# A change to a kernel

A Trainium2 kernel in Tile. Each change is traced through the code before it is run; then its result is given, and at the end why.

## The inputs

From the reference program:

~~~python
D_MODEL = 1024
BATCH = 1
SEQ = 1024
DEPTH = 1
CHUNK = 64
Q_BLOCK = 128
D_MIX = D_MODEL
SB_HEADS = 8
SB_HEAD_DIM = 64
DSA_HEADS = 8
DSA_HEAD_DIM = 64
DSA_KV_RANK = 128
IDX_HEADS = 8
IDX_DIM = 64
DSA_MAX_TOPK = 256
D_FF = 4 * D_MODEL
N_BUCKETS = 32
MAX_DISTANCE = 128
EPS = 1e-6
SB_QKV = 3 * SB_HEADS * SB_HEAD_DIM
DSA_Q = DSA_HEADS * DSA_KV_RANK
DSA_KV = DSA_KV_RANK
IDX_Q = IDX_HEADS * IDX_DIM
IDX_K = IDX_DIM
IDX_W = IDX_HEADS
D_IN_PROJ = SB_QKV + DSA_Q + DSA_KV + IDX_Q + IDX_K + IDX_W
SPLITS = [SB_QKV, SB_QKV + DSA_Q, SB_QKV + DSA_Q + DSA_KV,
          SB_QKV + DSA_Q + DSA_KV + IDX_Q, SB_QKV + DSA_Q + DSA_KV + IDX_Q + IDX_K]
kernel_name = "hybrid_stickbreak_dsa_adaln_trunk"
_drawn_inputs = setup_inputs
def setup_inputs(seed: int = 0) -> dict:
    key = jax.random.key(seed)
    ks = jax.random.split(key, 20)
    f32 = jnp.float32
    def nrm(k, shape, scale):
        return jax.random.normal(k, shape, f32) * scale
    def gain(k, shape):
        return 1.0 + 0.02 * jax.random.normal(k, shape, f32)
    return {
        "x": nrm(ks[0], (BATCH, SEQ, D_MODEL), 1.0),
        "c": nrm(ks[1], (BATCH, D_MODEL), 1.0),
        "w_mod": nrm(ks[2], (DEPTH, D_MODEL, 6 * D_MODEL), 0.5 * D_MODEL ** -0.5),
        "b_mod": nrm(ks[3], (DEPTH, 6 * D_MODEL), 0.02),
        "g_attn": gain(ks[4], (DEPTH, D_MODEL)),
        "w_in": nrm(ks[5], (DEPTH, D_MODEL, D_IN_PROJ), D_MODEL ** -0.5),
        "kv_norm_g": gain(ks[6], (DEPTH, DSA_KV_RANK)),
        "w_uv": nrm(ks[7], (DEPTH, DSA_HEADS, DSA_KV_RANK, DSA_HEAD_DIM), DSA_KV_RANK ** -0.5),
        "g_out_a": gain(ks[8], (DEPTH, SB_HEADS * SB_HEAD_DIM)),
        "g_out_b": gain(ks[9], (DEPTH, DSA_HEADS * DSA_HEAD_DIM)),
        "w_out": nrm(ks[10], (DEPTH, D_MIX, D_MODEL), D_MIX ** -0.5),
        "g_mlp": gain(ks[11], (DEPTH, D_MODEL)),
        "w_up": nrm(ks[12], (DEPTH, D_MODEL, D_FF), D_MODEL ** -0.5),
        "w_down": nrm(ks[13], (DEPTH, D_FF, D_MODEL), D_FF ** -0.5),
        "rel_bias": nrm(ks[14], (N_BUCKETS, DSA_HEADS), 0.2),
        "g_final": gain(ks[15], (D_MODEL,)),
    }
def setup_inputs(seed=0):
    import zlib
    import numpy as np
    out = dict(_drawn_inputs(seed))
    spreads = {}
    factors = {'g_attn': 5.461,
     'kv_norm_g': 8.0,
     'g_out_a': 8.0,
     'g_out_b': 8.0,
     'g_mlp': 6.756,
     'rel_bias': 5.292,
     'g_final': 2.839}
    for name, (base, spread) in spreads.items():
        noise = np.random.default_rng([zlib.crc32(name.encode()), seed]).standard_normal(out[name].shape)
        drawn = base * np.exp(spread * noise) if base else spread * noise
        out[name] = __import__('jax').numpy.asarray(drawn.astype(out[name].dtype))
    for name, factor in factors.items():
        out[name] = (out[name] * factor).astype(out[name].dtype)
    return out
~~~

## The kernel

This version passes the check below.

~~~python
from contextlib import ExitStack
import concourse.bass as bass
import concourse.tile as tile
from concourse import mybir
from concourse.masks import make_identity
from concourse._compat import with_exitstack
F32 = mybir.dt.float32
F32R = mybir.dt.float32r
BF16 = mybir.dt.bfloat16
I32 = mybir.dt.int32
AF = mybir.ActivationFunctionType
OP = mybir.AluOpType
PSUM = bass.MemoryType.PSUM
DRAM = bass.MemoryType.DRAM
P = 128
S = 1024
D = 1024
KT = 8
HD = 64
NB = 8
DFF = 4096
TOPK = 256
EPS = 1e-6
NEG = -1e30
LOW = -3e38
C_Q, C_K, C_V, C_DQ, C_KV, C_IQ, C_IK = 0, 512, 1024, 1536, 2560, 2688, 3200
FFG = 4
DBG = {}
@with_exitstack
def tile_trunk(ctx: ExitStack, tc: tile.TileContext, x, w_mod, w_in, w_uv, w_out, w_up, w_down,
               rel_bias, onehot, cT, b_modT, b_mod, g_attnT, g_mlpT, g_oT, kv_gT, g_final, out):
    nc = tc.nc
    V, A, G, T, SY = nc.vector, nc.scalar, nc.gpsimd, nc.tensor, nc.sync
    def dbg(name, ap):
        if name in DBG:
            SY.dma_start(DBG[name], ap)
    cp = ctx.enter_context(tc.tile_pool(name="const", bufs=1))
    hp = ctx.enter_context(tc.tile_pool(name="hpool", bufs=32))
    wp = ctx.enter_context(tc.tile_pool(name="wpool", bufs=2))
    dp = ctx.enter_context(tc.tile_pool(name="dram", bufs=1, space=DRAM))
    ident = cp.tile([P, P], F32, name="ident")
    make_identity(nc, ident)
    identb = cp.tile([P, P], BF16, name="identb")
    V.tensor_copy(identb, ident)
    ones = cp.tile([P, P], F32, name="ones")
    V.memset(ones, 1.0)
    mhalf = cp.tile([P, 1], F32, name="mhalf")
    V.memset(mhalf, -0.5)
    causal = cp.tile([P, P], BF16, name="causal")
    G.memset(causal, 0.0)
    G.affine_select(out=causal, in_=causal, compare_op=OP.is_gt, fill=NEG, base=0,
                    pattern=[[-1, P]], channel_multiplier=1)
    chunkm = cp.tile([P, P], BF16, name="chunkm")
    V.memset(chunkm, 0.0)
    V.memset(chunkm[0:64, 64:128], NEG)
    modT = cp.tile([P, 48], F32, name="modT")
    bmT = cp.tile([P, 48], F32, name="bmT")
    SY.dma_start(bmT, b_modT)
    gaT = cp.tile([P, 8], F32, name="gaT")
    SY.dma_start(gaT, g_attnT)
    gmT = cp.tile([P, 8], F32, name="gmT")
    SY.dma_start(gmT, g_mlpT)
    goT = cp.tile([P, 8], F32, name="goT")
    SY.dma_start(goT, g_oT)
    kvg = cp.tile([P, 1], F32, name="kvg")
    SY.dma_start(kvg, kv_gT)
    c_sb = cp.tile([P, 8], F32, name="c_sb")
    SY.dma_start(c_sb, cT)
    c_act = cp.tile([P, 8], F32, name="c_act")
    A.activation(c_act, c_sb, AF.Sigmoid)
    V.tensor_tensor(c_act, c_act, c_sb, op=OP.mult)
    def rstd(dst, ss, n):
        G.tensor_scalar(dst, ss, 1.0 / n, EPS, op0=OP.mult, op1=OP.add)
        G.tensor_tensor(dst, dst, mhalf[:, 0:1], op=OP.pow)
    def split(hi, lo, src, hi_eng=None, lo_eng=None):
        if hi_eng is V:
            V.tensor_copy(hi, src)
        else:
            A.activation(hi, src, AF.Copy)
        (lo_eng or V).tensor_tensor(lo, src, hi.bitcast(F32), op=OP.subtract)
    def mm3(ps, ah, al, bh, bl, start, stop):
        T.matmul(ps, ah, bh, start=start, stop=False)
        T.matmul(ps, ah, bl, start=False, stop=False)
        T.matmul(ps, al, bh, start=False, stop=stop)
    scr = {n: dp.tile([P, S], F32, name=f"o_{n}") for n in range(8)}
    biasd = dp.tile([8, 384], F32, name="biasd")
    hTh, hTl = {}, {}
    with ExitStack() as pctx:
        bp = pctx.enter_context(tc.tile_pool(name="bpool", bufs=1))
        pp = pctx.enter_context(tc.tile_pool(name="psb", bufs=1, space=PSUM))
        def ztile(name):
            return pp.tile([P, S], F32, tag="z", bufs=2, name=name)
        def pjtile(name):
            return pp.tile([P, 512], F32, tag="pj", bufs=1, name=name)
        def trtile(name):
            return pp.tile([P, 512], F32, tag="tr", bufs=2, name=name)
        def avtile(name):
            return pp.tile([P, 512], F32, tag="av", bufs=1, name=name)
        xnT = {}
        for hf in range(2):
            xs = []
            for t4 in range(4):
                tt = hf * 4 + t4
                xt = bp.tile([P, D], F32, tag="wk", bufs=4, name=f"x{tt}")
                SY.dma_start(xt, x[tt * P:(tt + 1) * P, :])
                st = bp.tile([P, 2], F32, tag="st", bufs=4, name=f"xst{tt}")
                jk = bp.tile([P, D], BF16, tag="jk", bufs=1, name=f"xjk{tt}")
                A.activation(jk, xt, AF.Square, accum_out=st[:, 0:1])
                rstd(st[:, 1:2], st[:, 0:1], D)
                V.tensor_scalar(xt, xt, st[:, 1:2], None, op0=OP.mult)
                xs.append(xt)
            for kt in range(KT):
                ps = trtile(f"xT{hf}_{kt}")
                for t4 in range(4):
                    T.transpose(ps[:, t4 * P:(t4 + 1) * P], xs[t4][:, kt * P:(kt + 1) * P], ident)
                if hf == 0:
                    xnT[kt] = bp.tile([P, S], F32, tag="qk" if kt < 6 else "kl", bufs=6 if kt < 6 else 2,
                                      name=f"xnT{kt}")
                A.activation(xnT[kt][:, hf * 512:(hf + 1) * 512], ps, AF.Copy)
        wm = w_mod.rearrange("(kt p) n -> p kt n", p=P)
        def mod_cols(ct, eng):
            raw = wp.tile([P, KT, P], F32, tag="wr", bufs=2, name=f"wm{ct}")
            eng.dma_start(raw, wm[:, :, ct * P:(ct + 1) * P])
            return raw
        A1 = cp.tile([P, 8], F32, name="A1")
        for kt in range(KT):
            for ct in (kt, 8 + kt):
                raw = mod_cols(ct, SY)
                ps = avtile(f"pm{ct}")
                for k in range(KT):
                    T.matmul(ps[:, 0:1], raw[:, k, :], c_act[:, k:k + 1], start=k == 0, stop=k == KT - 1)
                V.tensor_tensor(modT[:, ct:ct + 1], ps[:, 0:1], bmT[:, ct:ct + 1], op=OP.add)
            V.scalar_tensor_tensor(A1[:, kt:kt + 1], modT[:, 8 + kt:9 + kt], 1.0, gaT[:, kt:kt + 1],
                                   op0=OP.add, op1=OP.mult)
            for hf in range(2):
                hTh[kt, hf] = hp.tile([P, 512], F32R, tag="h", name=f"hh{kt}_{hf}")
                hTl[kt, hf] = hp.tile([P, 512], F32R, tag="h", name=f"hl{kt}_{hf}")
                src = xnT[kt][:, hf * 512:(hf + 1) * 512]
                A.activation(hTh[kt, hf], src, AF.Identity, bias=modT[:, kt:kt + 1], scale=A1[:, kt:kt + 1])
                V.tensor_scalar(src, src, A1[:, kt:kt + 1], modT[:, kt:kt + 1], op0=OP.mult, op1=OP.add)
                V.tensor_tensor(hTl[kt, hf], src, hTh[kt, hf].bitcast(F32), op=OP.subtract)
        dbg("hTh0", hTh[0, 0].bitcast(F32))
        wi = w_in.rearrange("(kt p) n -> p kt n", p=P)
        def wsplit(src, name, m=P):
            raw = wp.tile([P, KT, P], F32, tag="wr", bufs=2, name=f"wr{name}")
            SY.dma_start(raw[:, :, :m], src)
            hi = wp.tile([P, KT, P], F32R, tag="ws", bufs=4, name=f"wh{name}")
            lo = wp.tile([P, KT, P], F32R, tag="ws", bufs=4, name=f"wl{name}")
            split(hi[:, :, :m], lo[:, :, :m], raw[:, :, :m], A, G)
            return hi, lo
        def proj(ps, w, hf, m=P, c0=0, c1=512):
            hi, lo = w
            for kt in range(KT):
                mm3(ps, hi[:, kt, :m], lo[:, kt, :m], hTh[kt, hf][:, c0:c1], hTl[kt, hf][:, c0:c1],
                    kt == 0, kt == KT - 1)
        w = wsplit(wi[:, :, C_IK:C_IK + 72], "ik", 72)
        ikd = bp.tile([P, S], F32R, tag="qk", bufs=6, name="ikd")
        ikl = bp.tile([P, S], F32R, tag="kl", bufs=2, name="ikl")
        iwT = bp.tile([72, S], F32, tag="qk", bufs=6, name="iwT")
        for hf in range(2):
            cs = slice(hf * 512, hf * 512 + 512)
            ps = pjtile(f"ik{hf}")
            proj(ps[:72], w, hf, 72)
            A.activation(ikd[0:64, cs], ps[0:64], AF.Copy)
            A.activation(ikd[64:128, cs], ps[0:64], AF.Copy)
            A.activation(iwT[64:72, cs], ps[64:72], AF.Copy)
            V.tensor_tensor(ikl[0:64, cs], ps[0:64], ikd[0:64, cs].bitcast(F32), op=OP.subtract)
            V.tensor_tensor(ikl[64:128, cs], ps[0:64], ikd[0:64, cs].bitcast(F32), op=OP.subtract)
        iw = cp.tile([P, NB, 8], F32, name="iw")
        ps = avtile("iwps")
        for b in range(2, NB):
            T.transpose(ps[:, b * 8:b * 8 + 8], iwT[64:72, b * P:(b + 1) * P], ident[64:72, 64:72])
        V.tensor_scalar(iw[:, 2:, :], ps[:, 16:64].rearrange("p (b j) -> p b j", j=8), 8.0 ** -0.5, None, op0=OP.mult)
        widths = {b: P * (b + 1) for b in range(NB)}
        sc = {b: bp.tile([P, widths[b]], F32, name=f"sc{b}") for b in range(2, NB)}
        def stack_q(ps, cs, te, to):
            A.activation(te[0:64, cs], ps[0:64], AF.Copy)
            A.activation(to[64:128, cs], ps[64:128], AF.Copy)
            V.tensor_tensor(te[64:128, cs], ps[0:64], te[0:64, cs].bitcast(F32), op=OP.subtract)
            V.tensor_tensor(to[0:64, cs], ps[64:128], to[64:128, cs].bitcast(F32), op=OP.subtract)
        def qk2(ps, qs, kd, kl, par, qc, n, last):
            r = slice(64 * par, 64 * par + 64)
            for c0 in range(0, n, 512):
                c1 = min(n, c0 + 512)
                T.matmul(ps[:, c0:c1], qs[:, qc], kd[:, c0:c1], start=True, stop=False)
                T.matmul(ps[:, c0:c1], qs[r, qc], kl[r, c0:c1], start=False, stop=last and True)
        for t in range(4):
            w = wsplit(wi[:, :, C_IQ + t * P:C_IQ + (t + 1) * P], f"iq{t}")
            te = bp.tile([P, S], F32R, tag="qk", bufs=6, name=f"iqe{t}")
            to = bp.tile([P, S], F32R, tag="qk", bufs=6, name=f"iqo{t}")
            for hf, c0 in ((0, 256), (1, 0)):
                ps = pjtile(f"iq{t}_{hf}")
                proj(ps[:, c0:512], w, hf, P, c0, 512)
                stack_q(ps[:, c0:512], slice(hf * 512 + c0, hf * 512 + 512), te, to)
            for par, qs in ((0, te), (1, to)):
                j = 2 * t + par
                for b in range(2, NB):
                    n = widths[b]
                    z = ztile(f"iz{j}_{b}")
                    qk2(z, qs, ikd, ikl, par, slice(b * P, (b + 1) * P), n, True)
                    r = bp.tile([P, S], F32, tag="wk", bufs=4, name=f"ir{j}_{b}")
                    A.activation(r[:, :n], z[:, :n], AF.Relu, scale=0.125)
                    if j == 0:
                        V.tensor_scalar(sc[b], r[:, :n], iw[:, b, 0:1], None, op0=OP.mult)
                    else:
                        V.scalar_tensor_tensor(sc[b], r[:, :n], iw[:, b, j:j + 1], sc[b], op0=OP.mult, op1=OP.add)
        for b in range(2, NB):
            V.memset(sc[b][0:64, widths[b] - 64:], LOW)
            dbg(f"sc{b}", sc[b])
        mk = {b: bp.tile([P, widths[b]], BF16, name=f"mk{b}") for b in range(2, NB)}
        groups = [(2, 4, 6), (3, 5, 7)]
        thr, cnt, fb = {}, {}, {}
        for g in range(2):
            thr[g] = cp.tile([P, 3], I32, name=f"thr{g}")
            cnt[g] = cp.tile([P, 3], F32, name=f"cnt{g}")
            fb[g] = cp.tile([P, 3], I32, name=f"fb{g}")
            V.memset(thr[g], 0)
        def count(g, op):
            for j, b in enumerate(groups[g]):
                jk = bp.tile([P, S], BF16, tag="jk", bufs=1, name=f"tk_jk{b}")
                V.tensor_scalar(jk[:, :widths[b]], sc[b], thr[g].bitcast(F32)[:, j:j + 1], 0.5 - TOPK,
                                op0=op, op1=OP.add, accum_out=cnt[g][:, j:j + 1])
        def topk_step(i):
            for g in range(2):
                count(g, OP.is_ge)
                c = cnt[g].bitcast(I32)
                if i == 31:
                    V.tensor_scalar(thr[g], c, 31, 1 << 30, op0=OP.arith_shift_right, op1=OP.bitwise_xor)
                    continue
                V.tensor_scalar(fb[g], c, 31, i, op0=OP.logical_shift_right, op1=OP.logical_shift_left)
                V.scalar_tensor_tensor(thr[g], fb[g], (1 << i) >> 1, thr[g], op0=OP.bitwise_or, op1=OP.bitwise_xor)
        def topk_mask(b):
            g = b % 2
            j = groups[g].index(b)
            n = widths[b]
            t = thr[g].bitcast(F32)[:, j:j + 1]
            eq = bp.tile([P, S], F32, tag="wk", bufs=4, name=f"eq{b}")
            cs = bp.tile([P, S], F32, tag="wk", bufs=4, name=f"cs{b}")
            V.tensor_scalar(eq[:, :n], sc[b], t, None, op0=OP.is_equal)
            V.tensor_tensor_scan(cs[:, :n], eq[:, :n], eq[:, :n], 0.0, op0=OP.add, op1=OP.bypass)
            V.scalar_tensor_tensor(cs[:, :n], cs[:, :n], cnt[g][:, j:j + 1], eq[:, :n], op0=OP.is_le, op1=OP.mult)
            V.scalar_tensor_tensor(cs[:, :n], sc[b], t, cs[:, :n], op0=OP.is_gt, op1=OP.add)
            V.tensor_scalar(mk[b], cs[:, :n], -1.0, -NEG, op0=OP.add, op1=OP.mult)
            dbg(f"mk{b}", mk[b])
        va = {}
        def v_group(g):
            ws = []
            for k2 in range(2):
                raw = wp.tile([P, 4, 256], F32, tag="wr", bufs=2, name=f"wrv{g}_{k2}")
                SY.dma_start(raw, wi[:, 4 * k2:4 * k2 + 4, C_V + g * 256:C_V + (g + 1) * 256])
                hi = wp.tile([P, 4, 256], F32R, tag="ws", bufs=4, name=f"whv{g}_{k2}")
                lo = wp.tile([P, 4, 256], F32R, tag="ws", bufs=4, name=f"wlv{g}_{k2}")
                split(hi, lo, raw, A, G)
                ws.append((hi, lo))
            for t2 in range(4):
                vt = bp.tile([P, 2, 4, P], F32R, tag="va", bufs=5, name=f"va{g}_{t2}")
                ps = pjtile(f"v{g}_{t2}")
                for u in range(2):
                    tt = 2 * t2 + u
                    hf, c0 = tt // 4, (tt % 4) * P
                    for kt in range(KT):
                        hi, lo = ws[kt // 4]
                        mm3(ps[:, u * 256:(u + 1) * 256], hTh[kt, hf][:, c0:c0 + P], hTl[kt, hf][:, c0:c0 + P],
                            hi[:, kt % 4, :], lo[:, kt % 4, :], kt == 0, kt == KT - 1)
                v_split(vt, ps)
                va[g, t2] = vt
        def v_split(vt, ps):
            pv = ps.rearrange("p (u h d) -> p u h d", u=2, h=4)
            A.activation(vt[:, :, :, 0:64], pv, AF.Copy)
            V.tensor_tensor(vt[:, :, :, 64:128], pv, vt[:, :, :, 0:64].bitcast(F32), op=OP.subtract)
        def av_pair(i, w0, w1, vs, hh, ot, par, nm):
            ps = avtile(f"av{nm}_{i}")
            nk = 2 * i + 2
            for k0 in range(0, nk, 2):
                tr = trtile(f"tr{nm}_{i}_{k0}")
                last = k0 + 1 == nk - 1
                for u in range(2):
                    kt = k0 + u
                    if not (last and u == 1):
                        T.transpose(tr[:, u * 256:u * 256 + P], w0[:, kt * P:(kt + 1) * P], ident)
                    T.transpose(tr[:, u * 256 + (0 if last and u else P):][:, :P], w1[:, kt * P:(kt + 1) * P], ident)
                n = 384 if last else 512
                wt = bp.tile([P, 2, 512], F32R, tag="wt", bufs=2, name=f"wt{nm}_{i}_{k0}")
                A.activation(wt[:, 0, :n], tr[:, :n], AF.Copy)
                V.tensor_tensor(wt[:, 1, :n], tr[:, :n], wt[:, 0, :n].bitcast(F32), op=OP.subtract)
                for u in range(2):
                    kt = k0 + u
                    half = last and u == 1
                    dst = ps[:, P:256] if half else ps[:, 0:256]
                    vv = vs[kt // 2][:, kt % 2, hh, :]
                    for l in range(2):
                        rhs = wt[:, l, 256:384] if half else wt[:, l, u * 256:(u + 1) * 256]
                        T.matmul(dst, vv, rhs, start=kt == 0 and l == 0, stop=half and l == 1)
            tmp = bp.tile([64, 256], F32, tag="ot2", bufs=2, name=f"tm{nm}_{i}")
            A.activation(tmp, ps[64:128, 0:256], AF.Copy)
            V.tensor_tensor(ot[64 * par:64 * par + 64, i * 256:(i + 1) * 256], ps[0:64, 0:256], tmp, op=OP.add)
        def sb_project(pr):
            w = wsplit(wi[:, :, C_Q + pr * P:C_Q + (pr + 1) * P], f"q{pr}")
            qe = bp.tile([P, S], F32R, tag="qk", bufs=6, name=f"qe{pr}")
            qo = bp.tile([P, S], F32R, tag="qk", bufs=6, name=f"qo{pr}")
            for hf in range(2):
                ps = pjtile(f"q{pr}_{hf}")
                proj(ps, w, hf)
                stack_q(ps, slice(hf * 512, hf * 512 + 512), qe, qo)
            w = wsplit(wi[:, :, C_K + pr * P:C_K + (pr + 1) * P], f"k{pr}")
            ke = bp.tile([P, S], F32R, tag="qk", bufs=6, name=f"ke{pr}")
            ko = bp.tile([P, S], F32R, tag="qk", bufs=6, name=f"ko{pr}")
            kl = bp.tile([P, S], F32R, tag="kl", bufs=2, name=f"kl{pr}")
            for hf in range(2):
                cs = slice(hf * 512, hf * 512 + 512)
                ps = pjtile(f"k{pr}_{hf}")
                proj(ps, w, hf)
                for r in (0, 64):
                    A.activation(ke[r:r + 64, cs], ps[0:64], AF.Copy)
                    A.activation(ko[r:r + 64, cs], ps[64:128], AF.Copy)
                V.tensor_tensor(kl[0:64, cs], ps[0:64], ke[0:64, cs].bitcast(F32), op=OP.subtract)
                V.tensor_tensor(kl[64:128, cs], ps[64:128], ko[64:128, cs].bitcast(F32), op=OP.subtract)
            return (qe, ke), (qo, ko), kl
        def sb_head(pr, par, qkv, ot):
            q, k = qkv[par]
            kl = qkv[2]
            h = 2 * pr + par
            for i in range(4):
                ws = []
                for b in (2 * i, 2 * i + 1):
                    n = widths[b]
                    z = ztile(f"sz{h}_{b}")
                    qc = slice(b * P, (b + 1) * P)
                    r = slice(64 * par, 64 * par + 64)
                    for c0 in range(0, n, 512):
                        c1 = min(n, c0 + 512)
                        dg = c1 == n
                        T.matmul(z[:, c0:c1], q[:, qc], k[:, c0:c1], start=True, stop=False)
                        T.matmul(z[:, c0:c1], q[r, qc], kl[r, c0:c1], start=False, stop=not dg)
                        if dg:
                            T.matmul(z[:, n - P:n], identb, causal, start=False, stop=True)
                    be = bp.tile([P, S], F32, tag="wk", bufs=4, name=f"be{h}_{b}")
                    m = bp.tile([P, S], F32, tag="wk", bufs=4, name=f"m{h}_{b}")
                    A.activation(m[:, :n], z[:, :n], AF.Sigmoid, scale=-0.125)
                    A.activation(be[:, :n], z[:, :n], AF.Sigmoid, scale=0.125)
                    V.tensor_tensor_scan(m[:, :n][:, ::-1], m[:, :n][:, ::-1], m[:, :n][:, ::-1], 1.0,
                                         op0=OP.mult, op1=OP.bypass)
                    V.tensor_tensor(be[:, :n - 1], be[:, :n - 1], m[:, 1:n], op=OP.mult)
                    ws.append(be)
                g = h // 4
                av_pair(i, ws[0], ws[1], [va[g, t] for t in range(4)], h % 4, ot, par, f"s{h}")
        v_group(0)
        qkv = sb_project(0)
        it = 31
        for pr in range(4):
            nxt = sb_project(pr + 1) if pr < 3 else None
            if pr == 1:
                v_group(1)
            ot = bp.tile([P, S], F32, tag="ot", bufs=1, name=f"ota{pr}")
            for par in range(2):
                for _ in range(4 if pr or par else 8):
                    if it >= 0:
                        topk_step(it)
                        it -= 1
                sb_head(pr, par, qkv, ot)
            SY.dma_start(scr[pr], ot)
            dbg(f"oa{pr}", ot)
            qkv = nxt
        while it >= 0:
            topk_step(it)
            it -= 1
        for g in range(2):
            count(g, OP.is_gt)
            V.tensor_scalar(cnt[g], cnt[g], -1.0, 0.5, op0=OP.mult, op1=OP.add)
        for b in range(2, NB):
            topk_mask(b)
        w = wsplit(wi[:, :, C_KV:C_KV + P], "kv")
        kvh = bp.tile([P, S], F32R, tag="kl", bufs=2, name="kvh")
        kvl = bp.tile([P, S], F32R, tag="kl", bufs=2, name="kvl")
        for hf in range(2):
            cs = slice(hf * 512, hf * 512 + 512)
            ps = pjtile(f"kv{hf}")
            proj(ps, w, hf)
            sq = bp.tile([P, S], F32, tag="wk", bufs=4, name=f"kvsq{hf}")
            A.activation(sq[:, 0:512], ps, AF.Square)
            A.activation(sq[:, 512:], ps, AF.Copy)
            p2 = avtile(f"kvss{hf}")
            T.matmul(p2, ones, sq[:, 0:512], start=True, stop=True)
            rs = bp.tile([P, S], F32, tag="wk", bufs=4, name=f"kvrs{hf}")
            V.tensor_scalar(rs[:, :512], p2, 1.0 / P, EPS, op0=OP.mult, op1=OP.add)
            G.tensor_tensor(rs[:, :512], rs[:, :512], mhalf[:, 0:1].to_broadcast([P, 512]), op=OP.pow)
            V.scalar_tensor_tensor(sq[:, 512:], sq[:, 512:], kvg[:, 0:1], rs[:, :512], op0=OP.mult, op1=OP.mult)
            split(kvh[:, cs], kvl[:, cs], sq[:, 512:])
        dbg("kvh", kvh.bitcast(F32))
        rb = cp.tile([32, 8], F32, name="rb")
        SY.dma_start(rb, rel_bias)
        oh = bp.tile([32, 384], F32, tag="wk", bufs=4, name="oh")
        SY.dma_start(oh, onehot)
        ps = avtile("bias")
        T.matmul(ps[0:8, 0:384], rb, oh, start=True, stop=True)
        fb8 = bp.tile([8, 384], F32, tag="ot2", bufs=2, name="fb8")
        V.tensor_copy(fb8, ps[0:8, 0:384])
        SY.dma_start(biasd, fb8)
        vb = {}
        def vb_group(g):
            raw = wp.tile([P, 4, 64], F32, tag="wr", bufs=2, name=f"wru{g}")
            SY.dma_start(raw, w_uv[4 * g:4 * g + 4].rearrange("h r d -> r h d"))
            hi = wp.tile([P, 4, 64], F32R, tag="ws", bufs=4, name=f"whu{g}")
            lo = wp.tile([P, 4, 64], F32R, tag="ws", bufs=4, name=f"wlu{g}")
            split(hi, lo, raw, A, G)
            hi2, lo2 = hi.rearrange("p h d -> p (h d)"), lo.rearrange("p h d -> p (h d)")
            for t2 in range(4):
                vt = bp.tile([P, 2, 4, P], F32R, tag="va", bufs=5, name=f"vb{g}_{t2}")
                ps = pjtile(f"vb{g}_{t2}")
                for u in range(2):
                    cs = slice((2 * t2 + u) * P, (2 * t2 + u + 1) * P)
                    mm3(ps[:, u * 256:(u + 1) * 256], kvh[:, cs], kvl[:, cs], hi2, lo2, True, True)
                v_split(vt, ps)
                vb[g, t2] = vt
        def ds_project(h):
            w = wsplit(wi[:, :, C_DQ + h * P:C_DQ + (h + 1) * P], f"dq{h}")
            qh = bp.tile([P, S], F32R, tag="qk", bufs=6, name=f"dqh{h}")
            ql = bp.tile([P, S], F32R, tag="qk", bufs=6, name=f"dql{h}")
            for hf in range(2):
                cs = slice(hf * 512, hf * 512 + 512)
                ps = pjtile(f"dq{h}_{hf}")
                proj(ps, w, hf)
                A.activation(qh[:, cs], ps, AF.Copy, scale=P ** -0.5)
                V.scalar_tensor_tensor(ql[:, cs], ps, P ** -0.5, qh[:, cs].bitcast(F32), op0=OP.mult, op1=OP.subtract)
            nb = bp.tile([P, 256], F32, tag="nbias", bufs=2, name=f"nb{h}")
            src = bass.AP(tensor=biasd.tensor, offset=biasd[h:h + 1, 0:1].offset, ap=[[1, P], [1, 256]])
            SY.dma_start(nb, src)
            return qh, ql, nb[:, ::-1]
        def ds_head(h, prj, ot):
            qh, ql, nb = prj
            for i in range(4):
                ws = []
                for b in (2 * i, 2 * i + 1):
                    n = widths[b]
                    z = ztile(f"dz{h}_{b}")
                    qc = slice(b * P, (b + 1) * P)
                    for c0 in range(0, n, 512):
                        c1 = min(n, c0 + 512)
                        mm3(z[:, c0:c1], qh[:, qc], ql[:, qc], kvh[:, c0:c1], kvl[:, c0:c1], True, True)
                    nf = max(0, n - 256)
                    nn = n - nf
                    near = bp.tile([P, 256], F32, tag="near", bufs=2, name=f"nr{h}_{b}")
                    if b == 0:
                        G.tensor_tensor(near[:, :P], nb[:, P:], chunkm, op=OP.add)
                    elif b == 1:
                        G.tensor_copy(near[:, :P], nb[:, :P])
                        G.tensor_tensor(near[:, P:], nb[:, P:], chunkm, op=OP.add)
                    else:
                        G.tensor_tensor(near, nb, mk[b][:, nf:], op=OP.add)
                    st = bp.tile([P, 4], F32, tag="st", bufs=4, name=f"dst{h}_{b}")
                    l = bp.tile([P, S], F32, tag="wk", bufs=4, name=f"dl{h}_{b}")
                    V.tensor_tensor_reduce(l[:, nf:n], z[:, nf:n], near[:, :nn], -1.0, 3e38, OP.add, OP.min, st[:, 0:1])
                    mx = st[:, 0:1]
                    if nf:
                        V.tensor_tensor_reduce(l[:, :nf], z[:, :nf], mk[b][:, :nf], -1.0, mx, OP.add, OP.min, st[:, 1:2])
                        mx = st[:, 1:2]
                    A.activation(l[:, :n], l[:, :n], AF.Exp, bias=mx, scale=-1.0, accum_out=st[:, 2:3])
                    V.reciprocal(st[:, 3:4], st[:, 2:3])
                    V.tensor_scalar(l[:, :n], l[:, :n], st[:, 3:4], None, op0=OP.mult)
                    ws.append(l)
                g = h // 4
                av_pair(i, ws[0], ws[1], [vb[g, t] for t in range(4)], h % 4, ot, h % 2, f"d{h}")
        vb_group(0)
        prj = ds_project(0)
        for h in range(8):
            nxt = ds_project(h + 1) if h < 7 else None
            if h == 2:
                vb_group(1)
            if h % 2 == 0:
                ot = bp.tile([P, S], F32, tag="ot", bufs=1, name=f"otb{h}")
            ds_head(h, prj, ot)
            if h % 2:
                SY.dma_start(scr[4 + h // 2], ot)
                dbg(f"ob{h // 2}", ot)
            prj = nxt
    with ExitStack() as pctx:
        gp = pctx.enter_context(tc.tile_pool(name="gpool", bufs=1))
        pp = pctx.enter_context(tc.tile_pool(name="psc", bufs=1, space=PSUM))
        def ptile(name):
            return pp.tile([P, 512], F32, tag="p1", bufs=4, name=name)
        gate = {}
        for piece, ct0 in ((0, 16), (3, 40)):
            row = gp.tile([P, D], F32, tag="gate", bufs=2, name=f"gate{piece}")
            bm = gp.tile([P, D], F32, tag="of", bufs=2, name=f"gb{piece}")
            SY.dma_start(bm, b_mod[None, ct0 * P:ct0 * P + D].to_broadcast([P, D]))
            acc = gp.tile([P, D], F32, tag="of", bufs=2, name=f"ga{piece}")
            for k in range(KT):
                raw = wp.tile([P, D], F32, tag="wr", bufs=2, name=f"wg{piece}_{k}")
                SY.dma_start(raw, w_mod[k * P:(k + 1) * P, ct0 * P:ct0 * P + D])
                if k == 0:
                    V.tensor_scalar(acc, raw, c_act[:, 0:1], None, op0=OP.mult)
                else:
                    V.scalar_tensor_tensor(acc, raw, c_act[:, k:k + 1], acc, op0=OP.mult, op1=OP.add)
            for hf in range(2):
                cs = slice(hf * 512, hf * 512 + 512)
                ps = ptile(f"pg{piece}_{hf}")
                T.matmul(ps, ones, acc[:, cs], start=True, stop=True)
                V.tensor_tensor(row[:, cs], ps, bm[:, cs], op=OP.add)
            gate[piece] = row
        A2 = cp.tile([P, 8], F32, name="A2")
        ps = ptile("pm2")
        for ct in range(24, 40):
            raw = mod_cols(ct, SY)
            for k in range(KT):
                T.matmul(ps[:, ct - 24:ct - 23], raw[:, k, :], c_act[:, k:k + 1], start=k == 0, stop=k == KT - 1)
        V.tensor_tensor(modT[:, 24:40], ps[:, 0:16], bmT[:, 24:40], op=OP.add)
        V.scalar_tensor_tensor(A2, modT[:, 32:40], 1.0, gmT, op0=OP.add, op1=OP.mult)
        oh_, ol_ = {}, {}
        for g in range(2):
            ots = []
            for t in range(4):
                o = wp.tile([P, S], F32, tag="ws", bufs=4, name=f"of{g}_{t}")
                SY.dma_start(o, scr[4 * g + t])
                ots.append(o)
            for hf in range(2):
                cs = slice(hf * 512, hf * 512 + 512)
                ps = ptile(f"oss{g}_{hf}")
                for t in range(4):
                    sq = gp.tile([P, 512], F32, tag="sq", bufs=2, name=f"osq{g}_{t}_{hf}")
                    A.activation(sq, ots[t][:, cs], AF.Square)
                    T.matmul(ps, ones, sq, start=t == 0, stop=t == 3)
                rs = gp.tile([P, 512], F32, tag="sq", bufs=2, name=f"ors{g}_{hf}")
                V.tensor_scalar(rs, ps, 1.0 / 512, EPS, op0=OP.mult, op1=OP.add)
                G.tensor_tensor(rs, rs, mhalf[:, 0:1].to_broadcast([P, 512]), op=OP.pow)
                for t in range(4):
                    kt = 4 * g + t
                    V.scalar_tensor_tensor(ots[t][:, cs], ots[t][:, cs], goT[:, kt:kt + 1], rs, op0=OP.mult, op1=OP.mult)
                    oh_[kt, hf] = hp.tile([P, 512], F32R, tag="h", name=f"oh{kt}_{hf}")
                    ol_[kt, hf] = hp.tile([P, 512], F32R, tag="h", name=f"ol{kt}_{hf}")
                    split(oh_[kt, hf], ol_[kt, hf], ots[t][:, cs])
        woh, wol = {}, {}
        for kt in range(KT):
            raw = wp.tile([P, D], F32, tag="wr", bufs=2, name=f"wo{kt}")
            SY.dma_start(raw, w_out[kt * P:(kt + 1) * P, :])
            V.tensor_tensor(raw, raw, gate[0], op=OP.mult)
            woh[kt] = gp.tile([P, D], F32R, tag="g4", bufs=16, name=f"woh{kt}")
            wol[kt] = gp.tile([P, D], F32R, tag="g4", bufs=16, name=f"wol{kt}")
            split(woh[kt], wol[kt], raw, A, G)
        x1 = {}
        h2h, h2l = {}, {}
        for hf in range(2):
            xs = []
            for t4 in range(4):
                tt = hf * 4 + t4
                x1[tt] = gp.tile([P, D], F32, name=f"x1_{tt}")
                SY.dma_start(x1[tt], x[tt * P:(tt + 1) * P, :])
                for ch in range(2):
                    cs = slice(ch * 512, ch * 512 + 512)
                    ps = ptile(f"wo{tt}_{ch}")
                    for kt in range(KT):
                        c0 = t4 * P
                        mm3(ps, oh_[kt, hf][:, c0:c0 + P], ol_[kt, hf][:, c0:c0 + P], woh[kt][:, cs], wol[kt][:, cs],
                            kt == 0, kt == KT - 1)
                    V.tensor_tensor(x1[tt][:, cs], ps, x1[tt][:, cs], op=OP.add)
                dbg(f"x1_{tt}", x1[tt])
                st = gp.tile([P, 2], F32, tag="st2", bufs=4, name=f"h2st{tt}")
                xn = wp.tile([P, D], F32, tag="ws", bufs=4, name=f"xn2{tt}")
                A.activation(xn, x1[tt], AF.Square, accum_out=st[:, 0:1])
                rstd(st[:, 1:2], st[:, 0:1], D)
                V.tensor_scalar(xn, x1[tt], st[:, 1:2], None, op0=OP.mult)
                xs.append(xn)
            for kt in range(KT):
                ps = ptile(f"x2T{hf}_{kt}")
                for t4 in range(4):
                    T.transpose(ps[:, t4 * P:(t4 + 1) * P], xs[t4][:, kt * P:(kt + 1) * P], ident)
                h2h[kt, hf] = hp.tile([P, 512], F32R, tag="h", name=f"h2h{kt}_{hf}")
                h2l[kt, hf] = hp.tile([P, 512], F32R, tag="h", name=f"h2l{kt}_{hf}")
                full = gp.tile([P, 512], F32, tag="sq", bufs=2, name=f"h2f{kt}_{hf}")
                A.activation(full, ps, AF.Identity, bias=modT[:, 24 + kt:25 + kt], scale=A2[:, kt:kt + 1])
                split(h2h[kt, hf], h2l[kt, hf], full)
        wu = w_up.rearrange("(kt p) n -> p kt n", p=P)
        gfin = gp.tile([P, D], F32, tag="gate", bufs=2, name="gfin")
        SY.dma_start(gfin, g_final[None, :].to_broadcast([P, D]))
        NG = DFF // P // FFG
        for fg in range(NG):
            uh, ul, wdh, wdl = {}, {}, {}, {}
            for f in range(FFG):
                ft = fg * FFG + f
                wuh, wul = wsplit(wu[:, :, ft * P:(ft + 1) * P], f"up{ft}")
                uh[f] = gp.tile([P, S], F32R, tag="g4", bufs=16, name=f"uh{ft}")
                ul[f] = gp.tile([P, S], F32R, tag="g4", bufs=16, name=f"ul{ft}")
                for hf in range(2):
                    cs = slice(hf * 512, hf * 512 + 512)
                    ps = ptile(f"up{ft}_{hf}")
                    for kt in range(KT):
                        mm3(ps, wuh[:, kt, :], wul[:, kt, :], h2h[kt, hf], h2l[kt, hf], kt == 0, kt == KT - 1)
                    r = gp.tile([P, 512], F32, tag="sq", bufs=2, name=f"r{ft}_{hf}")
                    A.activation(r, ps, AF.Relu)
                    V.scalar_tensor_tensor(r, ps, 0.0, r, op0=OP.max, op1=OP.mult)
                    split(uh[f][:, cs], ul[f][:, cs], r)
                raw = wp.tile([P, D], F32, tag="wr", bufs=2, name=f"wd{ft}")
                SY.dma_start(raw, w_down[ft * P:(ft + 1) * P, :])
                V.tensor_tensor(raw, raw, gate[3], op=OP.mult)
                wdh[f] = gp.tile([P, D], F32R, tag="g4", bufs=16, name=f"wdh{ft}")
                wdl[f] = gp.tile([P, D], F32R, tag="g4", bufs=16, name=f"wdl{ft}")
                split(wdh[f], wdl[f], raw, A, G)
            for tt in range(8):
                for ch in range(2):
                    cs = slice(ch * 512, ch * 512 + 512)
                    ps = pp.tile([P, 512], F32, tag="p2", bufs=4, name=f"dn{fg}_{tt}_{ch}")
                    for f in range(FFG):
                        c0 = tt * P
                        mm3(ps, uh[f][:, c0:c0 + P], ul[f][:, c0:c0 + P], wdh[f][:, cs], wdl[f][:, cs],
                            f == 0, f == FFG - 1)
                    V.tensor_tensor(x1[tt][:, cs], ps, x1[tt][:, cs], op=OP.add)
                if fg == NG - 1:
                    st = gp.tile([P, 2], F32, tag="st2", bufs=4, name=f"fst{tt}")
                    y = gp.tile([P, D], F32, tag="of", bufs=2, name=f"y{tt}")
                    A.activation(y, x1[tt], AF.Square, accum_out=st[:, 0:1])
                    rstd(st[:, 1:2], st[:, 0:1], D)
                    V.scalar_tensor_tensor(y, x1[tt], st[:, 1:2], gfin, op0=OP.mult, op1=OP.mult)
                    SY.dma_start(out[tt * P:(tt + 1) * P, :], y)
def _onehot():
    import math
    import numpy as np
    rel = 127 - np.arange(384, dtype=np.int64)
    n = np.abs(rel)
    nf = np.maximum(n, 8).astype(np.float32)
    large = 8 + (np.log(nf / np.float32(8)) / np.float32(math.log(16.0)) * np.float32(8)).astype(np.int32)
    bucket = np.where(rel > 0, 16, 0) + np.where(n < 8, n, np.minimum(large, 15))
    m = (np.arange(32)[:, None] == bucket[None, :]).astype(np.float32)
    m[15] -= 1.0
    return m
def _layouts(i):
    import numpy as np
    cols = lambda a: np.asarray(a).reshape(-1, 128).T
    return {
        "x": np.asarray(i["x"])[0], "w_mod": np.asarray(i["w_mod"])[0], "w_in": np.asarray(i["w_in"])[0],
        "w_uv": np.asarray(i["w_uv"])[0], "w_out": np.asarray(i["w_out"])[0], "w_up": np.asarray(i["w_up"])[0],
        "w_down": np.asarray(i["w_down"])[0], "rel_bias": np.asarray(i["rel_bias"]), "onehot": _onehot(),
        "cT": cols(i["c"]), "b_modT": cols(i["b_mod"]), "b_mod": np.asarray(i["b_mod"])[0],
        "g_attnT": cols(i["g_attn"]), "g_mlpT": cols(i["g_mlp"]),
        "g_oT": np.concatenate([cols(i["g_out_a"]), cols(i["g_out_b"])], axis=1),
        "kv_gT": cols(i["kv_norm_g"]), "g_final": np.asarray(i["g_final"]),
    }
def kernel(**inputs):
    import numpy as _np
    import concourse.bacc as _bacc
    import concourse.tile as _tile
    from concourse import mybir as _mybir
    from concourse.bass_utils import run_bass_kernel_spmd as _run
    nc = _bacc.Bacc("TRN2", target_bir_lowering=False, num_devices=1)
    arrays, args = {}, {}
    for name, a in _layouts(inputs).items():
        a = _np.ascontiguousarray(a)
        arrays[f"in_{name}_dram"] = a
        args[name] = nc.dram_tensor(f"in_{name}_dram", a.shape, _mybir.dt.from_np(a.dtype), kind="ExternalInput").ap()
    o = nc.dram_tensor("out_0_dram", (S, D), _mybir.dt.float32, kind="ExternalOutput").ap()
    with _tile.TileContext(nc) as tc:
        tile_trunk(tc, out=o, **args)
    r = _run(nc, [arrays], core_ids=[0])
    return r.results[0]["out_0_dram"].reshape(1, S, D)
~~~

## The check

Each version is built for the chip and then run in the instruction-level simulator with its race detector on. The run must end, and the outputs must be finite and agree with the reference within bounds. A version can fail by a data race, a semaphore race, a deadlock, NaN or inf, wrong values, a read of memory that it has not written, or a refusal by the build. The simulator fills memory that was never written with NaN and refuses most reads of bytes that still belong to an earlier tile. Tile gives a tile its slot at its first write; tiles of one tag take their slots in the order in which the code first writes them, while other ready work may be reordered; a deadlock over slots is found when the kernel is built.

## Change 1, to the kernel above

~~~diff
--- before.py
+++ after.py
@@ -72,6 +72,15 @@
     def rstd(dst, ss, n):
         G.tensor_scalar(dst, ss, 1.0 / n, EPS, op0=OP.mult, op1=OP.add)
         G.tensor_tensor(dst, dst, mhalf[:, 0:1], op=OP.pow)
+    def row_rstd(ps, cols, sqs, n, st):
+        nt = sqs[0].shape[1] // P
+        for j in range(nt):
+            for t, sq in enumerate(sqs):
+                T.matmul(cols[:, j:j + 1], sq[:, j * P:(j + 1) * P], ones[:, 0:1], start=t == 0, stop=t == len(sqs) - 1)
+        V.tensor_scalar(st[:, 0:nt], cols[:, 0:nt], 1.0 / n, EPS, op0=OP.mult, op1=OP.add)
+        G.tensor_tensor(st[:, 0:nt], st[:, 0:nt], mhalf[:, 0:1].to_broadcast([P, nt]), op=OP.pow)
+        for j in range(nt):
+            T.matmul(ps[:, j * P:(j + 1) * P], st[:, j:j + 1].to_broadcast([P, P]), ident, start=True, stop=True)
     def split(hi, lo, src, hi_eng=None, lo_eng=None):
         if hi_eng is V:
             V.tensor_copy(hi, src)
@@ -379,13 +388,11 @@
             sq = bp.tile([P, S], F32, tag="wk", bufs=4, name=f"kvsq{hf}")
             A.activation(sq[:, 0:512], ps, AF.Square)
             A.activation(sq[:, 512:], ps, AF.Copy)
-            p2 = avtile(f"kvss{hf}")
-            T.matmul(p2, ones, sq[:, 0:512], start=True, stop=True)
-            rs = bp.tile([P, S], F32, tag="wk", bufs=4, name=f"kvrs{hf}")
-            V.tensor_scalar(rs[:, :512], p2, 1.0 / P, EPS, op0=OP.mult, op1=OP.add)
-            G.tensor_tensor(rs[:, :512], rs[:, :512], mhalf[:, 0:1].to_broadcast([P, 512]), op=OP.pow)
-            V.scalar_tensor_tensor(sq[:, 512:], sq[:, 512:], kvg[:, 0:1], rs[:, :512], op0=OP.mult, op1=OP.mult)
-            split(kvh[:, cs], kvl[:, cs], sq[:, 512:])
+            st = bp.tile([P, 4], F32, tag="st", bufs=4, name=f"kvst{hf}")
+        rs = pjtile(f"kvrs{hf}")
+        row_rstd(rs, avtile(f"kvss{hf}"), [sq[:, 0:512]], P, st)
+        V.scalar_tensor_tensor(sq[:, 512:], sq[:, 512:], kvg[:, 0:1], rs, op0=OP.mult, op1=OP.mult)
+        split(kvh[:, cs], kvl[:, cs], sq[:, 512:])
         dbg("kvh", kvh.bitcast(F32))
         rb = cp.tile([32, 8], F32, name="rb")
         SY.dma_start(rb, rel_bias)
@@ -514,14 +521,14 @@
                 ots.append(o)
             for hf in range(2):
                 cs = slice(hf * 512, hf * 512 + 512)
-                ps = ptile(f"oss{g}_{hf}")
+                sqs = []
                 for t in range(4):
-                    sq = gp.tile([P, 512], F32, tag="sq", bufs=2, name=f"osq{g}_{t}_{hf}")
+                    sq = gp.tile([P, 512], F32, tag="g4", bufs=16, name=f"osq{g}_{t}_{hf}")
                     A.activation(sq, ots[t][:, cs], AF.Square)
-                    T.matmul(ps, ones, sq, start=t == 0, stop=t == 3)
-                rs = gp.tile([P, 512], F32, tag="sq", bufs=2, name=f"ors{g}_{hf}")
-                V.tensor_scalar(rs, ps, 1.0 / 512, EPS, op0=OP.mult, op1=OP.add)
-                G.tensor_tensor(rs, rs, mhalf[:, 0:1].to_broadcast([P, 512]), op=OP.pow)
+                    sqs.append(sq)
+                rs = ptile(f"ors{g}_{hf}")
+                st = gp.tile([P, 4], F32, tag="st4", bufs=2, name=f"ost{g}_{hf}")
+                row_rstd(rs, ptile(f"oss{g}_{hf}"), sqs, 512, st)
                 for t in range(4):
                     kt = 4 * g + t
                     V.scalar_tensor_tensor(ots[t][:, cs], ots[t][:, cs], goT[:, kt:kt + 1], rs, op0=OP.mult, op1=OP.mult)
~~~

### Trace

1. The hunks, in order.
 - Hunk 1 adds `row_rstd(ps, cols, sqs, n, st)`. It uses TensorE matmuls into `cols` and `ps` (both PSUM), plus one VectorE and one GpSimd op on `st` (SBUF).
 - Hunk 2 reworks the KV norm. It drops the `wk` tile `kvrs` and the wide ones-matmul. It adds `st` (tag `st`, bufs 4) and a `pj` PSUM tile for `rs`, and keeps the `av` PSUM tile, now for the columns. Lines that wrote `kvh[:, cs]` and `kvl[:, cs]` are re-emitted at another indentation.
 - Hunk 3 reworks the output norms. The four squares move to tag `g4` (bufs 16), `rs` becomes a `p1` PSUM tile, and `st` gets new tag `st4` (bufs 2).

2. Arithmetic of `row_rstd`. For `sqs[0]` of shape [128, 512], `nt = 4`. At j=0, `T.matmul(cols[:, 0:1], sq[:, 0:128], ones[:, 0:1], ...)` gives cols[m,0] = sum over k of sq[k,m], the channel sum for token m. At j=3 it covers tokens 384..511. The last matmul has lhsT[k,m] = st[k,j] for every m and rhs `ident`, so out[m,n] = st[n,j]. That is the token's rstd repeated on every partition, the layout the removed `rs` had. The values are right.

3. Do the column groups destroy each other through `start`? With four squares, j=0 runs t=0..3 with start only at t=0. Then j=1 starts and clears the bits of the bank. Per the Trainium skill's PSUM page, `first_mm` clears bits and not data, and j=0's group is already finished. No group is resumed after another's start, so column 0 keeps its sum. The same holds for the four 128-column pieces of `ps`, each a single matmul with start=True.

4. Operand legality.
 - `V.tensor_scalar(st[:, 0:nt], cols[:, 0:nt], ...)` has one PSUM input and an SBUF output.
 - `G.tensor_tensor` touches only `st` and `mhalf`, both SBUF, as the GpSimd rule of that page requires.
 - `scalar_tensor_tensor` takes `sq[:, 512:]` or `ots[t][:, cs]` from SBUF and `rs` from PSUM. That is one PSUM tensor input, which is allowed.
 - `st[:, j:j + 1].to_broadcast([P, P])` as stationary has dim 0 stepping one row and a later step of 0. Its partition dimension is therefore legal. Both operands of that matmul are F32, as are those of the sum matmul.

5. PSUM space. The first scope has z 2x2 banks, pj 1, tr 2 and av 1, which makes 8 and is unchanged. The second has p1 4 and p2 4, also unchanged. The new `st4` tiles hold 16 bytes of data per partition each, so growth is small.

6. Hunk 2, run by hand. The loop `for hf in range(2):` stands at 8 spaces. Its body at 12 spaces now ends with `st = bp.tile([P, 4], ... name=f"kvst{hf}")`. The next line, `rs = pjtile(f"kvrs{hf}")`, stands at 8 spaces, as do `row_rstd`, the `scalar_tensor_tensor` and `split(kvh[:, cs], kvl[:, cs], sq[:, 512:])`.
 - Trip hf=0: `cs = slice(0, 512)`, `ps` is `kv0`, `sq` is `kvsq0`, both halves of `sq` are written, and `st` is `kvst0`. Nothing reads `kvsq0`.
 - Trip hf=1: `cs = slice(512, 1024)`, `ps` is `kv1`, `sq` is `kvsq1`, and `st` is `kvst1`.
 - After the loop, run once: `rs` is `kvrs1`, the sum is over `kvsq1`, and `split` writes `kvh[:, 512:1024]` and `kvl[:, 512:1024]`.

7. Does any other line write `kvh[:, 0:512]`? `kvh` and `kvl` are created just before the loop, and the only printed writer is that one `split`. `dbg("kvh", ...)` does nothing because `DBG` is empty, and it would read anyway. Columns 0..511 of both tiles stay unwritten under those names.

8. Who reads them? In `vb_group(0)`, t2=0, u=0: `cs = slice(0, 128)`, and `mm3(..., kvh[:, cs], kvl[:, cs], hi2, lo2, True, True)` reads `kvh[:, 0:128]`. With t2=1, u=1 it reads 384..511; only from t2=2 (columns 512..767) are the bytes real. In `ds_head(0, ...)`, i=0, b=0 reads `kvh[:, 0:128]`, and b=7 reads `kvh[:, 0:512]` as its first chunk. These reads are unconditional.

9. What lies in those bytes? Tag `kl` has 2 slots of [P, S]. Its earlier tiles are `xnT6`, `xnT7`, `ikl`, and `kl0` to `kl3`, one per `sb_project`. `kvh` and `kvl` take the two slots when the hf=1 `split` first writes them. Their first 2048 bytes per partition still hold values of an earlier occupant such as `kl2` or `kl3`. The simulator refuses most reads of bytes that still belong to an earlier tile, these matmul reads included, so this does not go on to a comparison of values.

10. Could a slot deadlock come sooner, at the build? `kvst0` is never written, so it takes no slot. `kvsq0` is written and has no reader beyond those writes, so its `wk` slot can be released. On `pj` (1 slot), `kv0` is read by two activations, then `kv1`, then `kvrs1` is first written after `kv1`'s readers. None of those readers depends on `kvrs1`. `kvrs1` is freed by the `scalar_tensor_tensor` before `vb0_0`. On `av`, `kvss1` is freed by the `tensor_scalar` before `bias`. No cycle forms.

11. Slots of `kl`. `kvh` and `kvl` wait for readers of the earlier `kl` tiles, all in `sb_head` and emitted before. Those readers need nothing from the KV stage, so there is no cycle.

12. Hunk 3. Per (g, hf) four `g4` tiles are written, 16 in all over 4 passes, and then `woh`/`wol` take 16 more in order. Each square's only readers are the column matmuls, so the slots free. `p1` uses two tiles per pass out of four slots: `oss` is released by the `tensor_scalar`, `ors` by the last `scalar_tensor_tensor`. Everything sits at the right indentation inside `for hf`, so both halves are processed.

13. Forecast. The helper and the output-norm hunk hold on paper. The KV hunk normalises and stores only tokens 512..1023, while `vb_group(0)` reads tokens 0..127 of `kvh` on every schedule. The first failure expected is the read of bytes that this tile never wrote and that belong to an earlier `kl` tile.

Verdict before the run: it reads memory that it has not written, or goes out of bounds (chance of passing: 2 in 100).

### Result

The version read memory that it had not written, or went out of bounds.

~~~text
RuntimeError: Attempt to read data for sbuf tensor kvh_4613 (id: 715) accessed memory that's potentially conflicting with
  - kl2_2485 (line 317, id: 369)
~~~

## Trying a fix

Steps 6 to 9 found it: `rs = pjtile(f"kvrs{hf}")` and the three statements after it left `for hf in range(2):`, so only `kvh[:, 512:1024]` is written. The message names `kvh_4613` reading bytes of `kl2_2485`, the earlier `kl` tile of step 9.

~~~diff
--- before.py
+++ after.py
@@ -390,8 +390,8 @@
             A.activation(sq[:, 512:], ps, AF.Copy)
             st = bp.tile([P, 4], F32, tag="st", bufs=4, name=f"kvst{hf}")
-        rs = pjtile(f"kvrs{hf}")
-        row_rstd(rs, avtile(f"kvss{hf}"), [sq[:, 0:512]], P, st)
-        V.scalar_tensor_tensor(sq[:, 512:], sq[:, 512:], kvg[:, 0:1], rs, op0=OP.mult, op1=OP.mult)
-        split(kvh[:, cs], kvl[:, cs], sq[:, 512:])
+            rs = pjtile(f"kvrs{hf}")
+            row_rstd(rs, avtile(f"kvss{hf}"), [sq[:, 0:512]], P, st)
+            V.scalar_tensor_tensor(sq[:, 512:], sq[:, 512:], kvg[:, 0:1], rs, op0=OP.mult, op1=OP.mult)
+            split(kvh[:, cs], kvl[:, cs], sq[:, 512:])
         dbg("kvh", kvh.bitcast(F32))
         rb = cp.tile([32, 8], F32, name="rb")
~~~

Both trips now write their 512 columns of `kvh` and `kvl` before `vb_group(0)` reads them. The one `pj` slot passes through `kv0`, `kvrs0`, `kv1`, `kvrs1`, each tile's readers being independent of the next, and `av` passes from `kvss0` to `kvss1` after the `tensor_scalar`. Tile sizes are unchanged. The remaining risk is a fault in `row_rstd` or the output-norm hunk that the first message hid, such as the step-0 stationary operand; its arithmetic holds on paper. Chance of passing: 90 in 100.

The patched version passed the check.

The pass confirms that with the four statements back in `for hf in range(2):` both halves of `kvh` and `kvl` are written before they are read; the patched version was not run on a chip. The patch cures the fault, adds no ordering beyond that of the loop, and gives up no part of the change. The column sums of `row_rstd` and the output-norm hunk passed only together with it, so no run tested either alone.

## Why change 1 failed

The deciding rule comes from the stated check: most reads of bytes that still belong to an earlier tile are refused, the matmul reads of `kvh` here included. Before the change, `split(kvh[:, cs], kvl[:, cs], sq[:, 512:])` stood inside the loop and ran once for each `cs`, so every column was written before the first reader.

A chip would be harmed too, by the code alone: the first 512 tokens' latent keys and values would be old `kl2` and `kl3` residue, giving wrong output (not run).

The trace in hindsight. The forecast of the trace was right. Step 6 decided it by running the loop by indentation; steps 7 to 9 found the missing writer, the unconditional readers and the old occupants.

One step is false in its words. Step 11: "readers of the earlier `kl` tiles, all in `sb_head`". `ikl` is read by `qk2` in the index stage, and `xnT6` and `xnT7` by the modulation loop; only `kl0` to `kl3` are read in `sb_head`. The conclusion stands, as those readers also come earlier.

The pass of the patched version settles for the check the doubts of steps 2 to 5 and 12; for the chip it settles none.

To carry over. When a change rewrites the tail of a loop over slices, run the loop by its indentation and confirm that every slice of the destination that is read later is still written before its first read.
